# A change to a kernel

A Trainium2 kernel in raw Bass. Each change is traced through the code before it is run; then its result is given, and at the end why.

## The inputs

From the reference program:

~~~python
D_MODEL = 1024
BATCH = 1
SEQ = 256
DEPTH = 2
N_EVEN = (DEPTH + 1) // 2
N_ODD = DEPTH // 2
D_FF = 2816
N_MOD = 9
EPS = 1e-6
ATT_HEADS = 4
ATT_QK_DIM = 64
ATT_V_DIM = 2 * ATT_QK_DIM
QK_COLS = ATT_HEADS * 2 * ATT_QK_DIM
ATT_WIDTH = ATT_HEADS * ATT_V_DIM
Q_BLOCK = 128
POOL_WINDOWS = (2, 4, 8, 16)
POOL_GROUPS = len(POOL_WINDOWS)
POOL_WIDTH = D_MODEL // 2
POOL_GROUP_DIM = POOL_WIDTH // POOL_GROUPS
AB_IN_WIDTH = 2 * QK_COLS + ATT_WIDTH + POOL_WIDTH
MIX_WIDTH = ATT_WIDTH + POOL_WIDTH
CONV_WIDTH = D_MODEL
CONV_K = 3
DN_HEADS = 4
DN_HEAD_DIM = 128
DN_KEY_DIM = DN_HEADS * DN_HEAD_DIM
DN_VAL_DIM = DN_HEADS * DN_HEAD_DIM
DN_CONV = 4
DN_CHUNK = 64
CV_CHANNELS = 512
CV_KERNEL = 31
MLA_HEADS = 4
MLA_Q_LORA = 384
MLA_KV_LORA = 256
MLA_NOPE = 128
MLA_ROPE = 64
MLA_V = 128
ATTN_BLOCK = 128
ROPE_THETA = 10000.0
N_BRANCHES = 3
DEEPNORM_ALPHA = (2 * DEPTH) ** 0.25
DEEPNORM_BETA = (8 * DEPTH) ** -0.25
NORM_EPS = 1e-5
D_IN = sum(IN_SIZES)
def setup_inputs(seed=0):
    out = dict(first_inputs(seed))
    for name, value in second_inputs(seed + 1).items():
        if name != "x":
            out[name + "_2"] = value
    return out
def setup_inputs(seed=0):
    import zlib
    import numpy as np
    out = dict(_drawn_inputs(seed))
    spreads = {}
    factors = {'qk_norm_g': 3.956,
     'lambda_q1': 8.0,
     'lambda_q2': 2.885,
     'subln_g': 2.708,
     'b_gate_2': 8.0,
     'dn_a_log_2': 4.011,
     'dn_dt_bias_2': 3.927,
     'dn_norm_w_2': 8.0,
     'cv_glu_b_2': 8.0,
     'cv_dw_b_2': 8.0,
     'cv_ln_g_2': 8.0,
     'cv_ln_b_2': 8.0,
     'cv_b_pw2_2': 8.0,
     'mla_q_norm_w_2': 8.0,
     'mla_w_uq_2': 2.761,
     'mla_kv_norm_w_2': 8.0}
    for name, (base, spread) in spreads.items():
        noise = np.random.default_rng([zlib.crc32(name.encode()), seed]).standard_normal(out[name].shape)
        drawn = base * np.exp(spread * noise) if base else spread * noise
        out[name] = jnp.asarray(drawn.astype(out[name].dtype))
    for name, factor in factors.items():
        out[name] = (out[name] * factor).astype(out[name].dtype)
    return out
~~~

## The kernel

This version passes the check below. Parts that the changes do not touch are left out, as marked.

~~~python
import math
from contextlib import ExitStack
import concourse.bass as bass
from concourse import mybir
F32 = mybir.dt.float32
F32R = mybir.dt.float32r
BF16 = mybir.dt.bfloat16
I32 = mybir.dt.int32
ALU = mybir.AluOpType
ACT = mybir.ActivationFunctionType
AX = mybir.AxisListType.X
ds = bass.ds
P = 128
T = 256
TT = T // P
D = 1024
KT = D // P
DFF = 2816
PAIRS = DFF // 256
RAW_RING, HI_RING = 5, 4
LEAD = 1
CH = 2048
# ... lines 23 to 41 left out
KR_AB = 72
LEVELS = 7
HALVES = 2 * (LEVELS - 1)
TAPS = 31
GATES = 3
MIX_MEM = 12288
def block_kernel(nc, a, out):
    keep = ExitStack()
    with keep:
        def sb(name, shape, dt=F32):
            return keep.enter_context(nc.sbuf_tensor(name, shape, dt))
        def sem(name):
            return keep.enter_context(nc.semaphore(name))
        first_byte = -(-nc.sbuf_base // 32) * 32
        w_lo = [sb(f"w_lo{i}", [P, CH], F32R) for i in range(RAW_RING)]
        raw = [nc.alloc_sbuf_tensor_at(f"raw{i}", [P, CH], F32, offset=first_byte + 4 * CH * i) for i in range(RAW_RING)]
        w_hi = [sb(f"w_hi{i}", [P, CH], F32R) for i in range(HI_RING)]
        xt = sb("xt", [P, TT, D])
        x_hi = sb("x_hi", [P, KT, T], F32R)
        x_lo = sb("x_lo", [P, KT, T], F32R)
# ... lines 62 to 83 left out
        probs = sb("probs", [P, 2, 2, T])
# ... lines 85 to 183 left out
        uq = carve(3, 768)
# ... lines 185 to 202 left out
        ps = keep.enter_context(nc.psum_tensor("ps", [P, 8, 512], F32))
# ... lines 204 to 246 left out
        evac = sem("evac")
# ... lines 248 to 289 left out
        glu_ready = sem("glu_ready")
# ... lines 291 to 308 left out
        s_mm = sem("s_mm")
        s_ready = sem("s_ready")
        ws_mm = sem("ws_mm")
        v_new = sem("v_new")
        o_mm = sem("o_mm")
        branch_free = sem("branch_free")
# ... lines 315 to 321 stand in the diff
        rope_done = sem("rope_done")
        rope_in = sem("rope_in")
        rope_sin = sem("rope_sin")
        rope_pow = sem("rope_pow")
# ... lines 326 to 402 left out
        def proj_bank(g):
            return g % 3 if g < 17 else (g - 17) % 3
# ... lines 405 to 411 left out
        def _(sp):
            at = Place()
            def slot_free(wait):
                if wait and at.n >= RAW_RING:
                    sp.wait_ge(chunk_used, at.n - RAW_RING + 1)
                return at.raw_slot()
            def load(src, kt, wait=True):
# ... lines 419 to 421 left out
                if kt > 1:
                    sp.dma_start(dst[:, kt // 2:kt, :], src[:, kt // 2:kt, :]).then_inc(landed[s], 16)
                    sp.dma_start(dst[:, 0:kt // 2, :], src[:, 0:kt // 2, :]).then_inc(landed[s], 16)
                else:
                    sp.dma_start(dst[:, :, 0:n // 2], src[:, :, 0:n // 2]).then_inc(landed[s], 16)
                    sp.dma_start(dst[:, :, n // 2:n], src[:, :, n // 2:n]).then_inc(landed[s], 16)
                at.n += 1
            def load_gu(wg, wu, start, half, wait=True):
                s = slot_free(wait)
                dst = raw[s][:].rearrange("p (k n) -> p k n", k=4)
                ks = slice(4 * half, 4 * half + 4)
                sp.dma_start(dst[:, :, 0:256], cols_of(wg, start)[:, ks, :]).then_inc(landed[s], 16)
                sp.dma_start(dst[:, :, 256:512], cols_of(wu, start)[:, ks, :]).then_inc(landed[s], 16)
# ... lines 435 to 439 left out
            def ffn_start(wg, wu, late=False):
                if late:
                    sp.wait_ge(ada_used, 10)
                load_gu(wg, wu, 0, 0)
                if late:
                    sp.wait_ge(ada_used, 16)
                load_gu(wg, wu, 0, 1)
            def ffn_rest(wg, wu, wd, c, gains=None):
# ... lines 448 to 453 left out
                sp.wait_ge(x_lo_ready, at_half(c, 1, 1))
                src = rows_of(wd, PAIRS - 1)
                dst = raw_d.rearrange("p (k n) -> p k n", k=2)
                sp.dma_start(dst[:, 0:1, :], src[:, 0:1, :]).then_inc(d_landed, 16)
                sp.dma_start(dst[:, 1:2, :], src[:, 1:2, :]).then_inc(d_landed, 16)
# ... lines 459 to 461 left out
            def ln_gains(l, j):
                for i, part in enumerate("gb"):
                    sp.dma_start(gain_shift[:, i, :], bc(a[f"ln{j + 1}_{part}_2"][l:l + 1, :], (P, D)))\
# ... lines 465 to 486 left out
            def load_kr_ab(w):
                s = slot_free(True)
                dst = raw[s][:, 0:KT * KR_AB].rearrange("p (k n) -> p k n", k=KT)
                sp.dma_start(dst[:, :, 0:64], cols_of(w, C_KR, 64)).then_inc(landed[s], 16)
                sp.dma_start(dst[:, :, 64:KR_AB], cols_of(w, C_AB, 8)).then_inc(landed[s], 16)
# ... lines 492 to 499 left out
            for lo_, hi_, src in rows:
                sp.dma_start(a_rows[lo_:hi_, :], src).then_inc(params_in, 16)
            sp.dma_start(b_rows[:, :, :], a["b_ada"].rearrange("l (r p) -> r l p", p=P)).then_inc(params_in, 16)
            for t in range(TT):
                sp.dma_start(xt[:, t, :], a["x"][0, t * P:(t + 1) * P, :]).then_inc(x_in, 16)
# ... lines 505 to 515 left out
            for l in range(2):
# ... lines 517 to 529 left out
                def gates(b, first=0):
                    for j in range(first, 4):
                        load(cols_of(w_in, C_GATE + D * b + 256 * j), KT)
                def branch(name):
                    for j in range(2):
# ... lines 535 to 545 stand in the diff
                branch("mla_w_o_2")
                sp.wait_ge(y_lo_ready, call_y(l, 4))
                ln_gains(l, 1)
                w_out = lay("w_out_2", l).rearrange("(k p) n -> p k n", p=P)
# ... lines 550 to 557 left out
            for t in range(TT):
                for half in range(2):
                    cols = slice(512 * half, 512 * half + 512)
                    sp.wait_ge(h_ready, at_half(border_b(1, 2), t, half))
                    sp.dma_start(out[0, t * P:(t + 1) * P, cols], xt[:, t, cols]).then_inc(stored, 16)
            sp.wait_ge(stored, 32 * TT)
        @block.gpsimd
        def _(pool):
# ... lines 566 to 699 left out
            for l in range(2):
# ... lines 701 to 715 left out
                for sh in range(TAPS):
                    j = TAPS - 1 - sh
                    if sh == 20:
                        head_power(call_h(l, 1), 4)
                    if sh == 27:
                        head_power(call_h(l, 2), 8)
                    for t in (3,):
                        wcol = cols3[:, 4 * j + t:4 * j + t + 1]
                        if sh == 0:
# ... lines 725 to 727 left out
                        else:
                            g.tensor_scalar(ptmp[:, 0, 0:T - sh], glu[:, t, 0:T - sh], wcol, None, ALU.mult)
                    pool.drain()
                    if sh:
                        for t in (3,):
                            g.tensor_tensor(conv[:, t, sh:T], conv[:, t, sh:T], ptmp[:, 0, 0:T - sh], ALU.add)
# ... lines 734 to 739 left out
        def _(pe):
            at = Place()
            def take(j=0):
                pe.wait_ge(lo_ready, at.n + j + 1)
                return (at.n + j) % HI_RING, (at.n + j) % RAW_RING
            def used(last):
                last.then_inc(chunk_used, 1)
                at.n += 1
            def split_mm(dst, wh, wl, vh, vl, start, stop_):
                pe.matmul(dst, wh, vh, start=start, stop=False, skip_group_check=True)
                pe.matmul(dst, wh, vl, start=False, stop=False, skip_group_check=True)
                return pe.matmul(dst, wl, vh, start=False, stop=stop_, skip_group_check=True)
            def cols_chunk(bank, vh, vl, kt=KT, n=256, waits=None, order=None, first=0, ms=None):
                s = take()
                h = w_hi[s[0]][:, 0:kt * n].rearrange("p (k n) -> p k n", k=kt)
                lw = w_lo[s[1]][:, 0:kt * n].rearrange("p (k n) -> p k n", k=kt)
                order = order or list(range(kt))
                for m in ms or range(n // P):
                    dst = ps[:, bank + m // 2, T * (m % 2):T * (m % 2) + T]
                    for i, k in enumerate(order):
                        if m == 0 and waits is not None:
                            waits(i)
                        last = split_mm(dst, h[:, k, m * P:m * P + P], lw[:, k, m * P:m * P + P],
                                        vh[:, first + k, :], vl[:, first + k, :], i == 0, i == kt - 1)
                if not ms or ms[-1] == n // P - 1:
                    used(last)
# ... lines 766 to 774 left out
            def gate_up(s, half, t, bank=None):
                dst = ps[:, t if bank is None else bank, :]
                h = w_hi[s[0]][:].rearrange("p (k n) -> p k n", k=4)
                lw = w_lo[s[1]][:].rearrange("p (k n) -> p k n", k=4)
                xs = slice(t * P, t * P + P)
                for i in range(4):
                    k = 4 * half + i
                    last = split_mm(dst, x_hi[:, k, xs], x_lo[:, k, xs], h[:, i, :], lw[:, i, :],
                                    k == 0, k == KT - 1)
                return last
            def to_model(h, lw, vh, vl, t, first, final, between=None):
# ... lines 786 to 789 left out
                for k, b in blocks:
                    cols = slice(512 * b, 512 * b + 512)
                    last = split_mm(ps[:, 4 + 2 * t + b, :], vh[k], vl[k], h[:, k, cols], lw[:, k, cols],
# ... lines 793 to 798 left out
            def rows_in(s, k=2):
                return (w_hi[s[0]][:, 0:k * D].rearrange("p (k n) -> p k n", k=k),
                        w_lo[s[1]][:, 0:k * D].rearrange("p (k n) -> p k n", k=k))
            def down(h, lw, t, first=False, final=False, between=None):
                return to_model(h, lw, [hid_hi[:, t, k, :] for k in range(2)], [hid_lo[:, t, k, :] for k in range(2)],
                                t, first, final, between)
            def turn_hid(tiles):
                for t in tiles:
# ... lines 807 to 824 left out
            def ffn(f, c, src, src_next, grp=None, params=None, last=False):
# ... lines 826 to 830 left out
                def pair(i, with_gates=False):
                    s = take()
# ... lines 833 to 835 left out
                    used(gate_up(s, 0, 1))
# ... lines 837 to 839 left out
                    s = take()
                    gate_up(s, 1, 0).then_inc(gu_ready, 1)
                    used(gate_up(s, 1, 1))
                    if with_gates:
                        gates(1)
                    s = take()
                    pe.wait_ge(hid_lo_ready, f * 12 + i)
                    down(*rows_in(s), 0)
                    used(down(*rows_in(s), 1))
                    if with_gates:
                        gates(2)
                s0 = take()
                x_ready(c, 0, 0)
                gate_up(s0, 0, 0)
                s1 = take(1)
# ... lines 855 to 857 left out
                s2 = take(2)
                gate_up(s2, 0, 0, EARLY)
                x_ready(c, 1, 0)
                used(gate_up(s0, 0, 1))
                x_ready(c, 1, 1)
                used(gate_up(s1, 1, 1))
                s3 = take(1)
# ... lines 865 to 868 left out
                used(gate_up(s2, 0, 1))
                used(gate_up(s3, 1, 1))
                s = take()
# ... lines 872 to 874 left out
                used(down(*rows_in(s), 0, True))
# ... lines 876 to 881 left out
                sa = take()
# ... lines 883 to 886 left out
                sb_ = take(1)
# ... lines 888 to 891 left out
                sd = take(2)
# ... lines 893 to 896 left out
                used(gate_up(sa, 0, 1))
# ... lines 898 to 903 left out
                used(gate_up(sb_, 1, 1))
                used(down(*rows_in(sd), 1))
# ... lines 906 to 913 left out
            def out_rows(s, ks, t, first=False, final=False):
                xs = slice(t * P, t * P + P)
                return to_model(*rows_in(s, len(ks)), [y_hi[:, k, xs] for k in ks], [y_lo[:, k, xs] for k in ks],
                                t, first, final)
            def head_sums(tiles, src, bank, ready, value):
                pe.wait_ge(ready, value)
                for i in range(tiles):
# ... lines 921 to 987 left out
            for _ in range(6):
# ... lines 989 to 991 left out
            def by_tokens(s, first_k, t, bank, parts=range(4)):
                h = w_hi[s[0]][:].rearrange("p (k n) -> p k n", k=4)
                lw = w_lo[s[1]][:].rearrange("p (k n) -> p k n", k=4)
                xs = slice(t * P, t * P + P)
                for i in parts:
                    k = first_k + i
                    last = split_mm(ps[:, bank, :], x_hi[:, k, xs], x_lo[:, k, xs], h[:, i, :], lw[:, i, :],
                                    k == 0, k == KT - 1)
                return last
            def mix_a0():
                slots = [take()]
                x_ready(1, 0, 0)
                by_tokens(slots[0], 0, 0, 0)
                slots.append(take(1))
# ... lines 1006 to 1008 left out
                slots.append(take(2))
# ... lines 1010 to 1013 left out
                for _ in range(4):
                    pe.matmul(ps[:, 1, :], hid_hi[:, 1, 0, :], d_hi[:, 0:512], start=True, stop=True)
                x_ready(1, 1, 0)
                used(by_tokens(slots[0], 0, 1, 1))
                x_ready(1, 1, 1)
                used(by_tokens(slots[1], 4, 1, 1))
                pe.wait_ge(lam_exp, 1)
                used(by_tokens(slots[2], 0, 1, 3))
                def head_squares(tiles):
                    for i in tiles:
# ... lines 1024 to 1034 left out
                for j in range(4):
                    pe.wait_ge(evac, j + 1)
                    cols_chunk(j % 2, x_hi, x_lo)
                    if j == 2:
                        pe.wait_ge(evac, 4)
                        head_squares(range(4))
                pe.wait_ge(evac, 6)
                head_squares(range(4, 8))
                s = take()
# ... lines 1044 to 1046 left out
                used(by_tokens(s, 4, 1, 3))
                def score(h, j, b, dst):
                    if h >= 2:
                        pe.wait_ge(hd_scaled, 2)
                    elif h == 0:
# ... lines 1052 to 1058 left out
                def pool_sums():
                    pe.wait_ge(pooled, 1)
                    pe.wait_ge(evac, 8)
# ... lines 1062 to 1074 left out
                def fill(it):
# ... lines 1076 to 1078 left out
                    elif it == 5:
                        out_slots.append(take())
# ... lines 1081 to 1084 left out
                    elif it == 6:
                        out_slots.append(take(1))
# ... lines 1087 to 1099 left out
                def last_turn():
                    pe.wait_ge(at_probs, 8)
                    used(out_rows(out_slots[0], (4, 5), 1, first=True))
                attention(0, 2, score, v_tok, pool_sums, fill, last_turn)
                s1, s2 = out_slots[1], take(1)
# ... lines 1105 to 1107 left out
                s3 = take(2)
                out_rows(s3, (2, 3), 0, final=True).then_inc(acc_ready, 1)
                half_rows(1)
                used(out_rows(s1, (6, 7), 1))
                pe.wait_ge(y_lo_ready, 4)
                used(out_rows(s2, (0, 1), 1))
                turn_x(2, 0, xn)
                used(out_rows(s3, (2, 3), 1, final=True))
            def mix_a1():
                s0 = take()
                x_ready(4, 0, 0)
                by_tokens(s0, 0, 0, 0)
                s1 = take(1)
# ... lines 1121 to 1123 left out
                s2 = take(2)
                by_tokens(s2, 0, 0, 1)
                x_ready(4, 1, 0)
                used(by_tokens(s0, 0, 1, 2))
                x_ready(4, 1, 1)
                used(by_tokens(s1, 4, 1, 2))
                used(by_tokens(s2, 0, 1, 3))
                s3 = take()
                by_tokens(s3, 4, 0, 1)
                used(by_tokens(s3, 4, 1, 3))
                def turn(j):
# ... lines 1135 to 1138 left out
                    cols_chunk(0, x_hi, x_lo)
# ... lines 1140 to 1143 left out
                    cols_chunk(1, x_hi, x_lo)
# ... lines 1145 to 1153 left out
                s0 = take()
                pe.wait_ge(y_lo_ready, 5)
                out_rows(s0, (0, 1), 0, first=True)
                used(out_rows(s0, (0, 1), 1, first=True))
                slots = [take(j) for j in range(2)]
# ... lines 1159 to 1161 left out
                slots.append(take(2))
                pe.wait_ge(y_lo_ready, 8)
                out_rows(slots[2], (6, 7), 0, final=True).then_inc(acc_ready, 1)
                for j in range(2):
                    used(out_rows(slots[j], (2 * j + 2, 2 * j + 3), 1))
                turn_x(5, 0, xn)
                used(out_rows(slots[2], (6, 7), 1, final=True))
            mix_a0()
            ffn(1, 2, xn, xn, 2)
            ffn(2, 3, xn, xn, 3)
            mix_a1()
            ffn(3, 5, xn, xt, 4)
# ... lines 1174 to 1183 stand in the diff
                by_tokens(s0, 0, 0, 3)
                s1 = take(1)
                x_ready(c, 0, 1)
                by_tokens(s1, 4, 0, 3, range(2))
# ... lines 1188 to 1190 left out
                used(by_tokens(s0, 0, 1, 2))
                x_ready(c, 1, 1)
                used(by_tokens(s1, 4, 1, 2))
# ... lines 1194 to 1200 left out
                for g in range(2):
                    proj(g)
                pe.wait_ge(g_copied, 2 * l + 2)
                proj(2)
                s = take()
                h = w_hi[s[0]][:, 0:KT * KR_AB].rearrange("p (k n) -> p k n", k=KT)
                lw = w_lo[s[1]][:, 0:KT * KR_AB].rearrange("p (k n) -> p k n", k=KT)
                for k in range(KT):
                    last = split_mm(ps[0:KR_AB, 3, 0:T], h[:, k, :], lw[:, k, :], x_hi[:, k, :], x_lo[:, k, :],
                                    k == 0, k == KT - 1)
                used(last)
                proj(3)
# ... lines 1213 to 1227 left out
                for g in range(4, 7):
                    proj(g)
                    pair_sums(g - 3)
                for g in range(7, 9):
                    proj(g)
                head_rows(16, 4, hd_scale, 2 * l + 1)
                for g in range(9, 11):
                    proj(g)
# ... lines 1236 to 1244 left out
                for g in range(11, 13):
                    proj(g, n=128 if g >= 12 else 256)
# ... lines 1247 to 1256 left out
                for g in range(13, 15):
                    proj(g, n=128)
# ... lines 1259 to 1267 left out
                proj(15, n=128)
                proj(16, n=128)
                def half(h):
                    return [(i, slice((i % 4) * P, (i % 4) * P + P)) for i in range(4 * h, 4 * h + 4)]
                LOW, HIGH = slice(0, 64), slice(64, P)
                def solve_mm(s, bank, i, lhs, rhs, keep_sum):
# ... lines 1274 to 1277 left out
                    if s + 1 < LEVELS:
                        tiles = ((LOW, LOW, LOW), (HIGH, HIGH, HIGH))
                    else:
                        tiles = ((HIGH, LOW, HIGH),) if keep_sum else ((LOW, HIGH, LOW),)
                    for k, m, n in tiles:
# ... lines 1283 to 1286 left out
                pe.wait_ge(evac, evac0 + 15)
# ... lines 1288 to 1296 left out
                for s in range(1, LEVELS):
# ... lines 1298 to 1319 left out
                    if s in (2, 3):
                        pe.wait_ge(evac, evac0 + 17)
# ... lines 1322 to 1332 left out
                for i in range(5):
                    square = work[:, 4 + i, :] if i < 4 else weights[:]
                    for t in range(TT):
                        c = t if i < 3 else 2 + t
# ... lines 1337 to 1351 stand in the diff
                    pe.matmul(dst[:, 0:P], u_sb[:, h, :], qk_dec[:, h, :], start=True, stop=True)
# ... lines 1353 to 1365 stand in the diff
                                         uq[:, k, 192 * h + P:192 * h + 192], low[:, k, :], start=(k == 0), stop=(k == 2))
                last.then_inc(mla_mm, 1)
                def branch_part(j, first, bank, ms=None, waits=True):
                    cols_chunk(bank, y_hi, y_lo, kt=4, n=512, first=first, ms=ms,
# ... lines 1370 to 1375 left out
                branch(0, 0, 4, lambda: pe.wait_ge(mla_sb, l * 3 + 1))
                proj(21)
                pe.wait_ge(branch_free, 2 * l + 1)
                for h in range(HEADS):
# ... lines 1380 to 1385 stand in the diff
                                         low[:, 3 + k, :], start=(k == 0), stop=(k == 1))
                last.then_inc(mla_mm, 1)
                proj(22)
                pe.wait_ge(mla_sb, l * 3 + 2)
# ... lines 1390 to 1398 left out
                proj(23)
# ... lines 1400 to 1408 left out
                proj(24)
                head_rows(4, 3, hd_scale, 2 * l + 2)
                pe.wait_ge(mla_sb, l * 3 + 3)
                pe.wait_ge(evac, evac0 + 25)
# ... lines 1413 to 1417 left out
                def first():
                    cols_chunk(7, x_hi, x_lo)
                def fill(it):
                    g, m = 26 + it // 2, it % 2
                    if it < 6:
                        if it == 0:
                            pe.wait_ge(cv_scaled, l * 2 + 2)
                        elif m == 0:
                            pe.wait_ge(evac, evac0 + (g - 1))
                        cols_chunk(3 if g % 2 == 0 else 7, x_hi, x_lo, ms=(m,))
                    elif it == 6:
                        pe.wait_ge(evac, evac0 + 28)
                        branch_part(1, 0, 7, (0, 1))
                    else:
                        pe.wait_ge(evac, evac0 + 29)
# ... lines 1433 to 1439 left out
                for j in range(2):
                    s = take()
                    out_rows(s, (j,), 0, first=j == 0)
                    used(out_rows(s, (j,), 1, first=j == 0))
                slots = [take()]
                y_pair(1)
                out_rows(slots[0], (2, 3), 0)
                slots.append(take(1))
                y_pair(2)
                out_rows(slots[1], (4, 5), 0)
                slots.append(take(2))
                y_pair(3)
                out_rows(slots[2], (6, 7), 0, final=True).then_inc(acc_ready, 1)
                for j in (0, 1):
                    used(out_rows(slots[j], (2 * j + 2, 2 * j + 3), 1))
                turn_x(border_b(l, 1), 0, xt)
                used(out_rows(slots[2], (6, 7), 1, final=True))
# ... lines 1457 to 1467 left out
        def _(act):
# ... lines 1469 to 1479 left out
            def round_of(cols):
                return f(w_hi[at.hi_slot()][:, cols], raw[at.raw_slot()][:, cols], ACT.Copy)
            def first_half():
                chunk_here()
                round_of(slice(0, chunk_cols(at.n) // 2))
            def second_half():
                n = chunk_cols(at.n)
                round_of(slice(n // 2, n)).then_inc(hi_ready, 1)
                at.n += 1
            def ahead(n):
                while at.n < min(n + lead[0], ALL_CHUNKS):
                    convert()
# ... lines 1492 to 1517 left out
            def rounded_x(c, t):
                for half in range(2):
                    act.wait_ge(xt_done, at_half(c, t, half))
                    f(x_hi[:, 4 * half:4 * half + 4, t * P:t * P + P], turned_x(t, half), ACT.Copy).then_inc(x_hi_ready, 1)
            def ffn(f_no, b, back, front=None, back_next=None):
# ... lines 1523 to 1528 left out
                def hid_rounded(count, tiles):
                    act.wait_ge(hid_turned, f_no * 12 + count)
                    t0, n = tiles[0], len(tiles)
# ... lines 1532 to 1606 left out
            def mix_a0(b):
# ... lines 1608 to 1611 left out
                for t in range(TT):
                    f(v_tok[:, t, :], ps[:, t, :], ACT.Copy).then_inc(evac, 1)
                for j in range(4):
# ... lines 1615 to 1618 left out
                    f(work[:, 2 * j:2 * j + 2, :], src, ACT.Square).then_inc(evac, 1)
                ahead(b + 10)
                chunk_done(b + 7)
                for t in range(TT):
                    f(u_tok[:, t, :], ps[:, 2 + t, :], ACT.Copy).then_inc(evac, 1)
# ... lines 1624 to 1639 left out
                def between(it):
# ... lines 1641 to 1643 left out
                    elif it < 5:
# ... lines 1645 to 1649 left out
                    elif it == 6:
# ... lines 1651 to 1681 left out
            def mixer_end(e, c):
                ahead(e + 4)
                squared(c, 0)
                first_half()
                normed(c, 0)
                second_half()
# ... lines 1688 to 1710 left out
            def mix_b(l):
                n0 = B_MIX + l * B_LAYER_CH
                def bank(g):
                    return ps[:, proj_bank(g), :]
# ... lines 1715 to 1725 left out
                def gate_out(g):
# ... lines 1727 to 1739 left out
                    last.then_inc(evac, 1)
# ... lines 1741 to 1744 left out
                for g in range(6):
# ... lines 1746 to 1752 left out
                    last.then_inc(evac, 1)
# ... lines 1754 to 1769 left out
                for g in (6, 7):
                    arrived(g)
                    f(z_act[:, 2 * (g - 6):2 * (g - 6) + 2, :], bank(g).rearrange("p (k n) -> p k n", k=2), ACT.Silu)\
                        .then_inc(evac, 1)
                def glu_out(g):
# ... lines 1775 to 1784 left out
                    last.then_inc(evac, 1)
# ... lines 1786 to 1795 left out
                def low_out(g):
                    arrived(g)
                    f(low[:, g - 12, :], bank(g)[:, 0:T], ACT.Copy).then_inc(evac, 1)
# ... lines 1799 to 1805 left out
                    f(dst[:, 4 * h:4 * h + 4, :], ps[:, bank + h, :].rearrange("p (h n) -> p h n", n=P), ACT.Copy)\
                        .then_inc(done, 1)
                for s in range(1, LEVELS):
                    for h in range(2):
# ... lines 1810 to 1820 stand in the diff
                gate_out(17)
                act.wait_ge(o_mm, l + 1)
                f(out_sb[:], two_banks(6), ACT.Copy)
                f(work[:, 0:4, :], two_banks(6), ACT.Square).then_inc(hd_sq, 1)
# ... lines 1825 to 1850 left out
                def between(it):
                    if it in (0, 1, 3, 6):
                        gate_out((25, 26, None, 27, None, None, 28)[it])
                    elif it == 5:
                        ahead(n0 + 34)
                    elif it == 7:
# ... lines 1857 to 1884 left out
        def _(dve):
# ... lines 1886 to 1892 left out
            def rest_of(cols):
                s = at.raw_slot()
                return v.tensor_tensor(w_lo[s][:, cols], raw[s][:, cols], w_hi[at.hi_slot()][:, cols].bitcast(F32),
                                       ALU.subtract)
            def first_half():
                if at.n < ALL_CHUNKS:
                    dve.wait_ge(hi_ready, at.n + 1)
                    rest_of(slice(0, chunk_cols(at.n) // 2))
            def second_half():
                if at.n == ALL_CHUNKS:
                    return
                n = chunk_cols(at.n)
                rest_of(slice(n // 2, n)).then_inc(lo_ready, 1)
                at.n += 1
            def ahead(n):
                while at.n < min(n + lead[0], ALL_CHUNKS):
                    convert()
# ... lines 1910 to 1924 left out
            def x_hi_half(c, t, half):
                ks, ts = slice(4 * half, 4 * half + 4), slice(t * P, t * P + P)
                dve.wait_ge(w_ready, at_half(c, t, half))
                v.tensor_copy(x_hi[:, ks, ts], x_fm[:, t, ks, :])
            def x_lo_half(t, half):
                ks, ts = slice(4 * half, 4 * half + 4), slice(t * P, t * P + P)
                lo_of(x_lo[:, ks, ts], x_fm[:, t, ks, :], x_hi[:, ks, ts]).then_inc(x_lo_ready, 1)
# ... lines 1932 to 1936 left out
            def x_lo_b(c, t):
                ts = slice(t * P, t * P + P)
                for half in range(2):
                    ks = slice(4 * half, 4 * half + 4)
                    dve.wait_ge(x_hi_ready, at_half(c - 6, t, half))
                    lo_of(x_lo[:, ks, ts], ps[:, 4 + 2 * t + half, :].rearrange("p (k n) -> p k n", k=4), x_hi[:, ks, ts])\
# ... lines 1943 to 1999 left out
            def ada(grp, n):
                gates = len(gate_blocks(grp))
                for at_ in range(ada_at[0], ada_at[0] + n):
# ... lines 2003 to 2009 left out
                    elif step == KT:
# ... lines 2011 to 2039 left out
            def ffn(f_no, b, back, border, grp=None, params=None):
# ... lines 2041 to 2045 left out
                def hid_rest(count, tiles):
                    dve.wait_ge(hid_hi_ready, f_no * 12 + count)
                    t0, n = tiles[0], len(tiles)
# ... lines 2049 to 2215 left out
            def border_rest(c):
                first_half()
                square_moment(c, 1)
                dve.wait_ge(rstd_ready, 2 * c + 2)
                second_half()
# ... lines 2221 to 2252 left out
            def mix_a0(b):
# ... lines 2254 to 2289 left out
                def between(it):
                    if it == 3:
                        y_rest(1, work, 2)
                    elif it == 5:
# ... lines 2294 to 2296 left out
                    elif it == 7:
# ... lines 2298 to 2327 left out
            def mix_a1(b):
                ahead(b + 5)
                for j in range(4):
# ... lines 2331 to 2357 left out
                    elif j == 3:
# ... lines 2359 to 2369 left out
            def mix_b(l):
                n0 = B_MIX + l * B_LAYER_CH
                def evacuated(g):
                    dve.wait_ge(evac, call_e(l, g + 1))
                def log_decay():
# ... lines 2375 to 2395 left out
                    v.scalar_tensor_tensor(out=gl[:, 5, :], in0=gl[:, 5, :], scalar=2.0, in1=gl[:, 0, :],
                                           op0=ALU.mult, op1=ALU.add)
                    dve.drain()
                    v.scalar_tensor_tensor(out=gl[:, 9, :].rearrange("p (t h) -> p t h", t=TT),
# ... lines 2400 to 2410 stand in the diff
                                                ALU.mult, ALU.add)
                            else:
# ... lines 2413 to 2419 stand in the diff
                for g in range(6):
                    ahead(n0 + pos(g) + 3)
                    evacuated(g)
                    for tap in (2, 1, 0):
                        sh = 3 - tap
                        for i in range(2):
                            t = 2 * g + i
                            last = v.scalar_tensor_tensor(
                                out=qkv[:, t, sh:T], in0=stage[:, T * i:T * i + T - sh],
                                scalar=cols2[:, 12 * tap + t:12 * tap + t + 1], in1=qkv[:, t, sh:T],
# ... lines 2430 to 2450 left out
                    last = v.tensor_tensor(qkv[:, 2 * i:2 * i + 2, :], qkv[:, 2 * i:2 * i + 2, :],
                                           ps[:, 4 + i, :].rearrange("p (k n) -> p k n", k=2), ALU.mult)
                last.then_inc(qk_hat, 1)
                ahead(n0 + 15)
# ... lines 2455 to 2460 stand in the diff
                for c in range(2):
                    v.tensor_tensor(emat[:, 4 * c:4 * c + 4, :], ps[:, 4 + c, :].rearrange("p (h n) -> p h n", n=P),
                                    bc(gcol[:, 4 * c:4 * c + 4].unsqueeze(2), (P, 4, P)), ALU.subtract)
                v.tensor_tensor(gl[:, 11, 0:4], ps[:, 4, :].rearrange("p (h n) -> p h n", n=P)[:, :, P - 1],
# ... lines 2465 to 2470 stand in the diff
                v.tensor_tensor(q_dec[:], q_dec[:], qkv[:, 0:4, P:T], ALU.mult)
                v.tensor_tensor(gl[:, 7, 0:4], gl[:, 10, 4:8], gl[:, 8, 0:4], ALU.mult)
                evacuated(11)
# ... lines 2474 to 2479 stand in the diff
                    v.tensor_tensor(amat[:, cs, :], emat[:, cs, :], ps[:, 4 + c, :].rearrange("p (h n) -> p h n", n=P), ALU.mult)
# ... lines 2481 to 2493 stand in the diff
                    v.tensor_tensor(k_tok[:, c, :].rearrange("p (h n) -> p h n", n=P),
                                    ps[:, 4 + c, :].rearrange("p (h n) -> p h n", n=P),
                                    bc(col.unsqueeze(2), (P, 4, P)), ALU.mult)
                    last = v.tensor_tensor(v_beta[:, c, :].rearrange("p (h n) -> p h n", n=P),
# ... lines 2498 to 2529 stand in the diff
                    r = 0 if i < 3 else T
                    last = v.scalar_tensor_tensor(out=low[:, i, :], in0=low[:, i, :], scalar=cols1[:, CB_QN + i:CB_QN + i + 1],
                                                  in1=ps[:, 3, r:r + T], op0=ALU.mult, op1=ALU.mult)
                last.then_inc(hd_scaled, 1)
                ahead(n0 + 22)
                taps(2)
                head_scales_begin(call_h(l, 2), 3, 8, 1.0 / P, B_EPS)
                ahead(n0 + 23)
                taps(1)
# ... lines 2539 to 2549 left out
                taps(4)
                ahead(n0 + 26)
                taps(2)
                chunk_done(n0 + 23)
                for i in range(4):
                    last = v.tensor_tensor(merged[:, 2 * i:2 * i + 2, :], gate[:, 2 * i:2 * i + 2, :],
# ... lines 2556 to 2562 stand in the diff
                v.tensor_tensor(rot_q[:], ps[0:64, 4:6, :].rearrange("p b (k n) -> p (b k) n", k=2),
                                bc(sin_t[:].unsqueeze(1), (64, HEADS, T)), ALU.mult)
                v.tensor_tensor(rot_k, ps[0:64, 3, 0:T], sin_t[:], ALU.mult)
                v.tensor_tensor(q_rope[:], q_rope[:], bc(cos_t[:].unsqueeze(1), (64, HEADS, T)), ALU.mult)
                v.tensor_tensor(k_rope[:], k_rope[:], cos_t[:], ALU.mult)
# ... lines 2568 to 2583 left out
                def between(it):
# ... lines 2585 to 2587 left out
                    elif it in (1, 2, 4):
# ... lines 2589 to 2605 left out
                for i in range(5):
                    if i == 0:
                        chunk_done(n0 + 34)
                    elif i == 2:
                        ahead(n0 + 38)
                        chunk_done(n0 + 35)
                    elif i == 3:
# ... lines 2613 to 2633 left out
            for l in range(2):
# ... lines 2635 to 2641 left out
                def ln_border(l, j):
                    def border(made, rest, n):
# ... lines 2644 to 2653 left out
                        if (l, j) != (1, 2):
                            first_half()
                        if (l, j) == (0, 2):
                            second_half()
# ... lines 2658 to 2660 left out
                second_half()
# ... lines 2662 to 2681 left out
~~~

## The check

Each version is built for the chip and then run in the instruction-level simulator with its race detector on. The run must end, and the outputs must be finite and agree with the reference within bounds. A version can fail by a data race, a semaphore race, a deadlock, NaN or inf, wrong values, a read of memory that it has not written, or a refusal by the build. The simulator fills memory that was never written with NaN and refuses most reads of bytes that still belong to an earlier tile.

## Change 1, to the kernel above

~~~diff
--- before.py
+++ after.py
@@ -315,7 +315,8 @@
         gate_sig = sem("gate_sig")
         cv_pool = sem("cv_pool")
         cv_dve = sem("cv_dve")
-        mla_w = sem("mla_w")
+        mla_uq = sem("mla_uq")
+        mla_ukv = sem("mla_ukv")
         mla_mm = sem("mla_mm")
         mla_sb = sem("mla_sb")
         rot_mm = sem("rot_mm")
@@ -535,11 +536,12 @@
                         load(cols_of(lay(name, l), 512 * j, 512), 4)
                 gates(0, 2)
                 branch("dn_w_o_2")
+                sp.wait_ge(s_mm, l + 1)
+                sp.dma_start(uq[:, :, :], a["mla_w_uq_2"][l:l + 1].rearrange("o (k p) n -> p (o k) n", p=P))\
+                    .then_inc(mla_uq, 16)
                 sp.wait_ge(o_mm, l + 1)
-                sp.dma_start(uq[:, :, :], a["mla_w_uq_2"][l:l + 1].rearrange("o (k p) n -> p (o k) n", p=P))\
-                    .then_inc(mla_w, 16)
                 sp.dma_start(ukv[:, :, :], a["mla_w_ukv_2"][l:l + 1].rearrange("o (k p) n -> p (o k) n", p=P))\
-                    .then_inc(mla_w, 16)
+                    .then_inc(mla_ukv, 16)
                 gates(1)
                 gates(2)
                 branch("cv_w_pw2_2")
@@ -1174,10 +1176,17 @@
             assert at.n == A_CHUNKS
             def mix_b(l):
                 evac0 = call_e(l, 0)
-                def proj(g, n=256):
+                def proj(g, n=256, ms=None):
                     if g >= 3:
                         pe.wait_ge(evac, evac0 + (g - 2))
-                    cols_chunk(proj_bank(g), x_hi, x_lo, n=n)
+                    cols_chunk(proj_bank(g), x_hi, x_lo, n=n, ms=ms)
+                def proj_part(s, g, m, ks):
+                    h = w_hi[s[0]][:].rearrange("p (k n) -> p k n", k=KT)
+                    lw = w_lo[s[1]][:].rearrange("p (k n) -> p k n", k=KT)
+                    for k in ks:
+                        last = split_mm(ps[:, proj_bank(g), T * m:T * m + T], h[:, k, m * P:m * P + P],
+                                        lw[:, k, m * P:m * P + P], x_hi[:, k, :], x_lo[:, k, :], k == 0, k == KT - 1)
+                    return last
                 c = border_b(l, 0)
                 s0 = take()
                 x_ready(c, 0, 0)
@@ -1337,15 +1346,20 @@
                         last = pe.matmul(ps[:, 3, c:c + 1], square[:, t * P:t * P + P], ones[:, 0:1],
                                          start=(i == 0 and t == 0), stop=(i in (2, 4)), skip_group_check=True)
                 last.then_inc(hd_stats, 1)
+                pe.wait_ge(evac, evac0 + 17)
+                s19 = take()
+                proj_part(s19, 19, 0, range(4))
                 pe.wait_ge(u_copied, l + 1)
                 for h in range(HEADS):
                     last = pe.matmul(ps[:, 7, h * P:h * P + P], k_tok[:, 0, h * P:h * P + P], u_sb[:, h, :],
                                      start=True, stop=True)
                 last.then_inc(s_mm, 1)
+                proj_part(s19, 19, 0, range(4, KT))
                 pe.wait_ge(s_ready, l + 1)
                 for h in range(HEADS):
                     last = pe.matmul(ps[:, 4, h * P:h * P + P], wt[:, h, :], s_state[:, h, :], start=True, stop=True)
                 last.then_inc(ws_mm, 1)
+                proj_part(s19, 19, 1, range(4))
                 pe.wait_ge(v_new, l + 1)
                 for h in range(HEADS):
                     dst = ps[:, 6 + h // 2, T * (h % 2):T * (h % 2) + T]
@@ -1353,13 +1367,14 @@
                     pe.matmul(dst[:, P:T], s_state[:, h, :], q_dec[:, h, :], start=True, stop=False)
                     last = pe.matmul(dst[:, P:T], u_sb[:, 4 + h, :], qk_dec[:, 4 + h, :], start=False, stop=True)
                 last.then_inc(o_mm, 1)
+                used(proj_part(s19, 19, 1, range(4, KT)))
                 head_rows(4, 3, hd_rstd, call_h(l, 1) + 1)
-                proj(19)
+                proj(20, ms=(0,))
                 pe.wait_ge(hd_scaled, l + 3)
                 head_sums(4, work, 3, hd_sq, sq_at(l, 1))
-                proj(20)
+                cols_chunk(proj_bank(20), x_hi, x_lo, ms=(1,))
                 head_rows(8, 4, hd_rstd, call_h(l, 2) + 1)
-                pe.wait_ge(mla_w, l * 32 + 32)
+                pe.wait_ge(mla_uq, l * 16 + 16)
                 for h in range(HEADS):
                     for k in range(3):
                         last = pe.matmul(ps[0:64, 6 + h // 2, T * (h % 2):T * (h % 2) + T],
@@ -1380,6 +1395,7 @@
                     for k in range(3):
                         pe.matmul(ps[:, 4 + h // 2, T * (h % 2):T * (h % 2) + T], uq[:, k, 192 * h:192 * h + P],
                                   low[:, k, :], start=(k == 0), stop=(k == 2))
+                pe.wait_ge(mla_ukv, l * 16 + 16)
                 for h in range(HEADS):
                     for k in range(2):
                         last = pe.matmul(ps[:, 6 + h // 2, T * (h % 2):T * (h % 2) + T], ukv[:, k, 256 * h:256 * h + P],
@@ -1810,11 +1826,7 @@
                         half_out(tmat, 4, h, t_mm, t_copied, l * HALVES + (2 * s - 1 + h))
                     for h in range(2):
                         half_out(emat, 2, h, e_mm, e_copied, l * HALVES + (2 * s - 1 + h))
-                    if s == 1:
-                        ahead(n0 + 20)
-                        first_half()
-                    elif s == 2:
-                        second_half()
+                ahead(n0 + 21)
                 act.wait_ge(u_mm, l + 1)
                 f(u_sb[:], ps[:, 4:6, :].rearrange("p b (h n) -> p (b h) n", n=P), ACT.Copy)
                 f(wt[:], ps[:, 6, :].rearrange("p (h n) -> p h n", n=P), ACT.Copy).then_inc(u_copied, 1)
@@ -2400,11 +2412,15 @@
                                            in0=gl[:, 5, :].rearrange("p (t h) -> p t h", t=TT), scalar=-1.0,
                                            in1=bc(gl[:, 4, 0:4].unsqueeze(1), (P, TT, 4)), op0=ALU.mult, op1=ALU.mult)\
                         .then_inc(g_ready, 1)
-                tap_at = [0]
-                def taps(n):
-                    for sh in range(tap_at[0], tap_at[0] + n):
-                        j = TAPS - 1 - sh
-                        for t in (0, 1, 2):
+                tap_at = [0, 0, 0]
+                def taps(n, tiles=(0, 1, 2)):
+                    for _ in range(n):
+                        for t in tiles:
+                            sh = tap_at[t]
+                            if sh == TAPS:
+                                continue
+                            tap_at[t] += 1
+                            j = TAPS - 1 - sh
                             wcol = cols3[:, 4 * j + t:4 * j + t + 1]
                             if sh == 0:
                                 v.tensor_scalar(conv[:, t, :], glu[:, t, :], wcol, cols1[:, CB_DW + t:CB_DW + t + 1],
@@ -2413,7 +2429,6 @@
                                 v.scalar_tensor_tensor(out=conv[:, t, sh:T], in0=glu[:, t, 0:T - sh], scalar=wcol,
                                                        in1=conv[:, t, sh:T], op0=ALU.mult, op1=ALU.add)
                         dve.drain()
-                    tap_at[0] += n
                 def level(s):
                     return v.scalar_tensor_tensor(out=bmat, in0=bc(levels[:].unsqueeze(1), (P, 8, P)), scalar=s + 1.0,
                                                   in1=amat, op0=ALU.is_equal, op1=ALU.mult)
@@ -2455,6 +2470,8 @@
                 evacuated(9)
                 v.tensor_tensor(glu[:, 0:2, :], glu[:, 0:2, :], sig[:], ALU.mult).then_inc(glu_ready, 1)
                 ahead(n0 + 16)
+                dve.drain()
+                taps(4, (0, 1))
                 dve.wait_ge(g_mm, l + 1)
                 v.tensor_copy(gcol[:], ps[:, 3, 64:72])
                 dve.drain()
@@ -2465,6 +2482,7 @@
                                 gcol[:, 0:4], ALU.subtract)
                 dve.drain()
                 v.tensor_scalar(emat[:], emat[:], 0.0, None, ALU.min).then_inc(dec_in, 1)
+                taps(3, (0, 1))
                 ahead(n0 + 17)
                 dve.wait_ge(dec_exp, l + 1)
                 v.tensor_tensor(emat[:], emat[:], bc(tri[:].unsqueeze(1), (P, 8, P)), ALU.mult)
@@ -2474,6 +2492,7 @@
                 v.tensor_tensor(glu[:, 2:4, :], glu[:, 2:4, :], sig[:], ALU.mult).then_inc(glu_ready, 1)
                 ahead(n0 + 18)
                 dve.drain()
+                taps(1)
                 dve.wait_ge(kk_mm, l + 1)
                 for c in range(2):
                     cs = slice(4 * c, 4 * c + 4)
@@ -2481,13 +2500,13 @@
                     v.tensor_tensor(qk_dec[:, cs, :], emat[:, cs, :], ps[:, 6 + c, :].rearrange("p (h n) -> p h n", n=P), ALU.mult)
                 dve.drain()
                 v.tensor_tensor(amat[:], amat[:], tmat[:], ALU.mult).then_inc(a_ready, 1)
-                ahead(n0 + 20)
                 dve.drain()
                 level(0)
                 dve.drain()
                 v.tensor_tensor(emat[:], bmat[:], bc(ident[:].unsqueeze(1), (P, 8, P)), ALU.add).then_inc(e_first, 1)
                 dve.drain()
                 level(1).then_inc(b_ready, 1)
+                ahead(n0 + 19)
                 dve.wait_ge(tok_mm, l + 1)
                 for c in range(2):
                     col = gl[:, 8, 4:8] if c == 0 else gl[:, 7, 0:4]
@@ -2498,32 +2517,30 @@
                                            ps[:, 6 + c, :].rearrange("p (h n) -> p h n", n=P),
                                            bc(gl[:, 10, 4 * c:4 * c + 4].unsqueeze(2), (P, 4, P)), ALU.mult)
                 last.then_inc(tok_done, 1)
-                ahead(n0 + 19)
                 def d_out(value):
                     for h in range(2):
                         dve.wait_ge(d_mm, value + h)
                         v.tensor_copy(dmat[:, 4 * h:4 * h + 4, :], ps[:, 6 + h, :].rearrange("p (h n) -> p h n", n=P))\
                             .then_inc(d_copied, 1)
                 d_out(l * HALVES + 1)
-                ahead(n0 + 20)
                 for s in range(1, LEVELS):
                     if s + 1 < LEVELS:
                         dve.wait_ge(t_mm, l * HALVES + 2 * s)
                         level(s + 1).then_inc(b_ready, 1)
                         d_out(l * HALVES + (2 * s + 1))
-                    taps(1)
-                    if s == 3:
-                        ahead(n0 + 21)
+                ahead(n0 + 20)
+                taps(1)
                 dve.wait_ge(hd_stats, call_h(l, 1) + 1)
                 v.tensor_scalar(moment[:, 0:2], ps[:, 3, 0:2], 1.0 / 384, B_EPS, ALU.mult, ALU.add)
                 v.tensor_scalar(moment[:, 2:4], ps[:, 3, 2:4], 1.0 / 256, B_EPS, ALU.mult, ALU.add).then_inc(hd_moment, 1)
-                taps(4)
+                taps(1)
                 dve.wait_ge(s_mm, l + 1)
                 v.tensor_copy(s_state[:], ps[:, 7, :].rearrange("p (h n) -> p h n", n=P)).then_inc(s_ready, 1)
                 taps(1)
                 dve.wait_ge(ws_mm, l + 1)
                 v.tensor_tensor(u_sb[:, 4:8, :], u_sb[:, 4:8, :], ps[:, 4, :].rearrange("p (h n) -> p h n", n=P), ALU.subtract)\
                     .then_inc(v_new, 1)
+                ahead(n0 + 21)
                 taps(2)
                 dve.wait_ge(hd_rows, call_h(l, 1) + 1)
                 for i in range(5):
@@ -2556,7 +2573,7 @@
                                            ps[:, 4 + i, :].rearrange("p (k n) -> p k n", k=2), ALU.mult)
                 last.then_inc(branch_free, 1)
                 ahead(n0 + 27)
-                taps(TAPS - tap_at[0])
+                taps(TAPS - tap_at[2])
                 dve.drain().then_inc(cv_dve, 1)
                 ahead(n0 + 28)
                 dve.wait_ge(rot_mm, l + 1)
~~~

### Trace

1. The diff, in order.
 - Semaphores: `mla_w` becomes `mla_uq` and `mla_ukv`.
 - SP: the `uq` DMA moves to after `s_mm`; `ukv` stays after `o_mm`.
 - PE: `proj` gains `ms`; `proj_part` is new.
 - PE: gate projection 19 is split into four pieces, in bank `proj_bank(19)` = (19-17)%3 = 2, around `s_mm`, `ws_mm` and `o_mm`. Projection 20 (bank 0) is split by `ms`. The `mla_uq` and `mla_ukv` waits are placed.
 - ACT: the conversions inside the level loop become `ahead(n0 + 21)` after it.
 - DVE: `tap_at` is per tile, taps start earlier, and the `ahead` calls move.

2. Semaphore counts. Each layer has one `uq` DMA adding 16 to `mla_uq`, and PE waits `l * 16 + 16`: 16, then 32. `mla_ukv` is the same. `dma_start` increments by 16, and the Trainium skill (DMA page) says only the full count means that all data has landed. Layer 1's `uq` DMA is issued after `s_mm` reaches 2, long after PE passed 16. Could PE read `ukv` before its wait? In the printed code the first `ukv[:, k, ...]` matmul comes directly after `pe.wait_ge(mla_ukv, ...)`, and the `uq` matmuls before it are covered by `mla_uq`. Closed.

3. Does the early `uq` DMA overwrite live bytes? `uq = carve(3, 768)` spans 2304 fp32, 9216 bytes per partition; what it overlays is left out. After `s_mm`, PE still reads `wt`, `s_state`, `u_sb`, `qk_dec` and `q_dec`. `k_tok[:, 0, ...]` is last read by the matmuls that end in `s_mm`, and `v_beta` and `emat` have no printed reader later. The new wait fits an overlay on those. If `uq` covered `qk_dec` or `q_dec` it would race with the `o_mm` matmuls. The deciding offsets are not printed, so this stays a residual risk.

4. Chunk numbering. Where is g=19? The merge of banks 4 to 7 follows `chunk_done(n0 + 23)`. SP loads `gates(0, 2)` (g=19, 20) and then the two chunks of `dn_w_o_2`. If the second of those is n0+23, then g=20 is n0+21 and g=19 is n0+20. Forward check: g=21..24 are 24..27, g=25..28 are 28..31, cv is 32, 33 and mla is 34, 35, which matches `chunk_done(n0 + 34)` and `chunk_done(n0 + 35)` at the end.

5. Can PE wait for chunk 20 while DVE waits for PE? `s19 = take()` now precedes the `s_mm` matmuls and needs `lo_ready` at n0+21. DVE runs `ahead(n0 + 20)` before waiting on `hd_stats` and `s_mm`; `ahead(n0 + 21)` comes only after `ws_mm`. The loop is `while at.n < min(n + lead[0], ...)`. With lead 1, `ahead(n0 + 20)` leaves `at.n` = n0+21, so chunk 20 is done. With lead 0 it would be a deadlock. `LEAD = 1` is printed. `ahead(n0 + 38)` after `chunk_done(n0 + 34)` fits lead 1 too, since chunk 38 reuses the high slot of 34. The assignment of `lead[0]` is left out; lead 1 is the supported reading.

6. ACT side. DVE's chunk 20 needs `hi_ready` at n0+21. ACT leaves the level loop, runs `ahead(n0 + 21)` (chunks up to 21), then waits for `u_mm`. Chunk 21's high slot was chunk 17's (g=14), used before the levels. SP's load of chunk 20 needs `chunk_used` at n0+16, and chunk 23 needs n0+19, that is g=15 at chunk 18, used before `s19`. SP thus reaches its `s_mm` wait without needing chunk 19 or 20 used. No cycle.

7. Does moving DVE's `ahead` starve the levels? DVE formerly asked for n0+20 before `level(0)`; now n0+19 after `b_ready` and before `tok_mm`. Its high part was already available at an earlier point, or the passing version would have stopped there. Chunk 19 (g=16) has its low part before DVE waits on `tok_mm`, so PE's projections 15 and 16 are fed. Chunk 18 comes from `ahead(n0 + 18)`. Closed.

8. Bank 2 for `proj_part`. `half_out(emat, 2, h, ...)` reads banks 2 and 3 by ACT. Could the early projection collide with the last such read? The `hd_stats` matmuls already write bank 3 beforehand, and u/w need the finished inverse; ACT copies h=0 (bank 2) before h=1 (bank 3). A wait on the second copy covers both. The actual `e_copied` wait is left out, but bank 3's reuse already needs it. Projection 14's contents in bank 2 are gone by `pe.wait_ge(evac, evac0 + 17)`.

9. Accumulation. For m=0: k 0..3, then other banks (7), then k 4..7; start only at k=0. For m=1: k 0..3, banks 4, 6 and 7 intervening, then 4..7. The Trainium skill (PSUM page) says a first matmul clears the bits of the whole bank. m=1's start comes after m=0 is complete, and the written data stays. No other start reaches bank 2 between the parts. `used` falls only on the final part, so ACT's `arrived(19)` cannot pass early. `s19` slots are held until then; chunk 24, which reuses high slot 20%4, needs that `used`.

10. Projection 20. `proj(20, ms=(0,))` waits for evac0+18, which is `gate_out(17)`, run by ACT before its `o_mm` wait. `ms[-1] == 1` is false for (0,), so no `used`; the second call takes the same `at.n`, does m=1 and calls `used`. Chunk 21's low part comes from DVE's `ahead(n0 + 21)` after `v_new`, before `hd_rows`; PE's preceding `head_rows` needs `hd_rstd`, whose moment DVE had issued before `s_mm`. `head_sums` then writes bank 3, not bank 0. No cycle.

11. Taps. Tiles 0 and 1 take sh 0..3, then 4..6, then 7 with tile 2 at sh 0. `glu[:, 0:2]` is multiplied and drained before the first; `glu[:, 2:4]` is multiplied and drained before tile 2 begins. Each pass ends in `dve.drain()`, so `conv[:, t]` is re-read only after a drain. The last call does `TAPS - tap_at[2]` passes; tiles 0 and 1, seven ahead, skip at `sh == TAPS`. All 31 taps run once per tile before `cv_dve`.

12. `conv` is written earlier, before `g_mm`. Does it alias something still read? Its allocation is left out. Pool writes `conv[:, 3]` from its own tap loop, so part of it is already live in this stage; tiles 0 and 1 are not proven by that. The previous layer's readers are long past. No printed line shows a conflict.

13. Weighing. Printed counts, banks and chunk order agree on a run that ends with the same arithmetic. The riskiest access is the `uq` DMA gated by `sp.wait_ge(s_mm, l + 1)`; it closes if `uq` overlays buffers last read by then, which that chosen wait fits. A race there or over early `conv` is the main residual, followed by a deadlock if `lead[0]` were 0. The forecast is a pass.

Verdict before the run: it passes the check (chance of passing: 73 in 100).

### Result

The version passed the check. It also gave the right result on a Trainium2 chip.

## Why change 1 passed

A near version failed with a data race:

~~~text
RaceCondition: Single-core race (core 0)
READ(probs) without proper synchronization with prior op WRITE(probs) which is DVE instruction #912, but this READ is only synchronized with DVE instructions through #904.
Prior Instruction I-19943 : DVE TensorTensor wait:S[evac]>=18 out=[dt.float32@probs_set:[[1024, 128], [1, 512]]] in=[dt.float32@probs_set:[[1024, 128], [1, 512]], dt.float32@hid_set:[[512, 128], [1, 512]]] op=AluOpType.mult  update:S[glu_ready]++1
[cut]
~~~

From that version to this one:

~~~diff
--- before.py
+++ after.py
@@ -2471,4 +2471,5 @@
                 v.tensor_tensor(glu[:, 0:2, :], glu[:, 0:2, :], sig[:], ALU.mult).then_inc(glu_ready, 1)
                 ahead(n0 + 16)
+                dve.drain()
                 taps(4, (0, 1))
                 dve.wait_ge(g_mm, l + 1)
@@ -2491,6 +2492,6 @@
                 v.tensor_tensor(glu[:, 2:4, :], glu[:, 2:4, :], sig[:], ALU.mult).then_inc(glu_ready, 1)
                 ahead(n0 + 18)
+                dve.drain()
                 taps(1)
-                dve.drain()
                 dve.wait_ge(kk_mm, l + 1)
                 for c in range(2):
~~~

The easiest break was the DVE read-after-write on `glu`. `taps(4, (0, 1))` now runs soon after `v.tensor_tensor(glu[:, 0:2, :], glu[:, 0:2, :], sig[:], ALU.mult)`, on the same engine. Between them stands only `ahead(n0 + 16)`, which does not order the result, so `dve.drain()` before the taps must do it.

The near version lacked that drain. Its message names DVE #912, a TensorTensor with `op=AluOpType.mult` that updates `glu_ready`; the reader was synchronized only through #904. The reader is not named, but is likely a first tap reading the product: `probs` is the allocation behind that view. The wait `S[evac]>=18` fits `evacuated(9)` in layer 0, since eight earlier `evac` increments plus ten give 18.

The same order was wrong at `glu[:, 2:4]`, where `taps(1)` preceded the drain. The first report does not show that second pair, so its failure alone was not run. This version drains before both.

The rule comes from the message and from the Trainium skill's Vector page, which says program order and the automatic pipeline flush do not make a same-engine read-after-write safe. Before the change the taps started only inside the level loop, after several explicit drains.

The trace in hindsight. The forecast was right. Step 11 decided the case that the near run tests: it says both products are "multiplied and drained" before their taps. It was treated as routine, while step 13 called the `uq` DMA the riskiest access. One detail of step 9 is false: the bank 4 matmuls that end in `ws_mm` come before the first part of m=1, so only banks 6 and 7 intervene between its two parts. The conclusion of that step stands, since none of these matmuls touches bank 2.

The pass settles the doubts over `uq` in steps 3 and 13, early `conv` in step 12 and `lead[0]` in step 5 for the simulated run. Steps 3, 8 and 12 rested on left-out lines. The chunk positions in steps 4 and 6 were inferred from `chunk_done(n0 + 23)` and the end of the layer; the early chunks, such as g=14 at 17, were never counted from the first `take()`.

To carry over. When DVE work is moved up to fill a wait, check that an explicit drain, or a semaphore wait that covers the write, stands between each DVE write and the first moved instruction that reads it, even on the same queue.
